# A change to a kernel

A Trainium2 kernel in Tile. Each change is traced through the code before it is run; then its result is given, and at the end why.

## The inputs

From the reference program:

~~~python
D_MODEL = 1024
BATCH = 1
SEQ = 512
DEPTH = 1
CONV_CH = D_MODEL // 2
CONV_WIDTH = 31
MLA_HEADS = 8
QK_NOPE = D_MODEL // 16
QK_ROPE = D_MODEL // 32
V_DIM = D_MODEL // 16
Q_LORA = 3 * D_MODEL // 8
KV_LORA = D_MODEL // 4
N_BRANCH = 2
IN_COLS = 2 * CONV_CH + Q_LORA + KV_LORA + QK_ROPE + N_BRANCH * D_MODEL
MEM_LEN = 256
X_HEADS = 4
X_HEAD_DIM = D_MODEL // 8
D_FF = 4 * D_MODEL
Q_BLOCK = 128
ROPE_THETA = 10000.0
EPS = 1e-6
CHUNK = 128
A_WIDTH = D_MODEL
A_GROUPS = 8
A_GROUP_DIM = A_WIDTH // A_GROUPS
N_HEADS = 16
HEAD_DIM = 64
B_WIDTH = N_HEADS * HEAD_DIM
DILATED_PATTERNS = ((128, 1), (512, 4), (2048, 16))
BLOCK = 128
N_BRANCHES = 2
NEG_INF = -1e30
IN_COLS_2 = 3 * A_WIDTH + 4 * B_WIDTH + N_BRANCHES * D_MODEL
_drawn_inputs = setup_inputs
def setup_inputs(seed=0):
    out = dict(first_inputs(seed))
    for name, value in second_inputs(seed + 1).items():
        if name != "x":
            out[name + "_2"] = value
    return out
def setup_inputs(seed=0):
    import zlib
    import numpy as np
    out = dict(_drawn_inputs(seed))
    spreads = {}
    factors = {'norm_mix_g': 6.6,
     'conv_b': 3.83,
     'conv_ln_g': 6.507,
     'conv_ln_b': 7.825,
     'q_norm_g': 8.0,
     'kv_norm_g': 8.0,
     'norm_xattn_g': 8.0,
     'norm_mem_g': 8.0,
     'norm_mlp_g': 8.065,
     'final_norm_g': 2.682,
     'b_s_2': 8.232,
     'g_v_2': 25.124}
    for name, (base, spread) in spreads.items():
        noise = np.random.default_rng([zlib.crc32(name.encode()), seed]).standard_normal(out[name].shape)
        drawn = base * np.exp(spread * noise) if base else spread * noise
        out[name] = __import__('jax').numpy.asarray(drawn.astype(out[name].dtype))
    for name, factor in factors.items():
        out[name] = (out[name] * factor).astype(out[name].dtype)
    return out
~~~

## The kernel

This version passes the check below. Parts that the changes do not touch are left out, as marked.

~~~python
import math
from contextlib import ExitStack
import numpy as np
import concourse.bass as bass
import concourse.tile as tile
from concourse import mybir
F32 = mybir.dt.float32
F32R = mybir.dt.float32r
I32 = mybir.dt.int32
AF = mybir.ActivationFunctionType
ALU = mybir.AluOpType
PSUM = bass.MemoryType.PSUM
P = 128
T = 512
NB = T // P
D = 1024
KT = D // P
MEM = 256
EPS = 1e-6
CAUSAL = [P, 2 * P, 3 * P, 4 * P]
NEG = -1.0e30
CONV_W = 31
LATE_GATES = 5
CO = [(0, 0, 0), (0, 0, 0), (0, 0, 2), (2, 2, 2)]
NP = 1
GB = [(n,) for n in range(8)]
XORD = "q0 s0 q1 s1 q2 s2 v o0 q3 s3 o1 o2 o3"
KN = (2, 4, 6, 7)
GT = [(1, 1, 0), (3, 0, 0), (0, 0, 0), (0, 0, 0)]
IN_ORDER = [(t[0], int(t[1])) for t in "l0 l1 g0 v0 g1 v1 g2 v2 g3 v3 l2 l3 l4".split()]
XN, QN = 0, 8
RN = 2
NW, WN = 4, 256
W0S, W1P = 2, 4
GELU_C = math.sqrt(2.0 / math.pi)
_COLS = {}
_ncol = 0
for _name, _n in (
    ("norm_mix_g", 8), ("conv_w", 4 * CONV_W), ("conv_b", 4), ("conv_ln_g", 4), ("conv_ln_b", 4),
    ("q_norm_g", 3), ("kv_norm_g", 2), ("norm_xattn_g", 8), ("norm_mem_g", 8), ("norm_mlp_g", 8),
    ("final_norm_g", 8), ("g_norm_2", 8), ("g_v_2", 8),
):
    _COLS[_name] = _ncol
    _ncol += _n
NCOLS = _ncol
C_IDENT, C_SEL, C_INVF, C_PHASE, C_BIAS, NCONST = 0, 128, 256, 257, 258, 258 + T
def f(ap):
    return ap.bitcast(F32)
class Kernel:
    def __init__(self, tc, io):
        self.tc, self.nc, self.io = tc, tc.nc, io
        self.heads = self.p_turn = 0
        self.due = []
    def gcol(self, name, i, n=1):
        c = _COLS[name] + i
        return self.gains[:, c:c + n]
    def weights(self, src, pieces=1, early=150):
        w, steps = self.weight_steps(src, pieces, early)
        for step in steps:
            step()
        return w
    def weight_steps(self, src, pieces, early):
        nc = self.nc
        raw = self.wraw.tile([P, 1024], F32, tag="wraw", name="wraw")
        hi = self.wsp.tile([P, 1024], F32R, tag="wh", name="wh")
        lo = self.wsp.tile([P, 1024], F32R, tag="wl", name="wl")
        n = 1024 // pieces
        def step(c):
            s = slice(c, c + n)
            with self.early(early):
                nc.sync.dma_start(out=raw[:, s], in_=src[:, s])
                nc.scalar.copy(hi[:, s], raw[:, s])
                nc.vector.tensor_sub(lo[:, s], raw[:, s], f(hi[:, s]))
        return (hi, lo), [lambda c=c: step(c) for c in range(0, 1024, n)]
    def defer(self, k, fn):
        self.due.append([k, fn])
    def tick(self):
        for d in self.due:
            d[0] -= 1
        while True:
            d = next((d for d in self.due if d[0] <= 0), None)
            if d is None:
                return
            self.due.remove(d)
            d[1]()
    def flush(self):
        while self.due:
            self.tick()
    def early(self, n):
        return self.tc.high_priority(offset=n)
    def late(self, n):
        return self.tc.high_priority(offset=-n)
    def mm3(self, out, st, mv, start, stop):
        mm = self.nc.tensor.matmul
        mm(out, st[0], mv[0], start=start, stop=False)
        mm(out, st[0], mv[1], start=False, stop=False)
        mm(out, st[1], mv[0], start=False, stop=stop)
    def ntile(self, ps, w, base, kts, x, stride=P, m=P, first=True, last=True):
        for i in range(kts):
            s = slice(base + i * stride, base + i * stride + m)
            self.mm3(ps, (w[0][:, s], w[1][:, s]), x[i], first and i == 0, last and i == kts - 1)
            self.tick()
    def ps_mm(self, name="mm"):
        return self.ps.tile([P, T], F32, tag="mm", name=name, bufs=3)
    def ps_s(self, name="s"):
        return self.ps.tile([P, T], F32, tag="s", name=name, bufs=2)
    def ps_t(self, name="pt"):
        return self.ps.tile([P, T], F32, tag="pt", name=name, bufs=2)
    def ps_o(self, name="o"):
        return self.ps.tile([P, T], F32, tag="o", name=name, bufs=1)
    def t1(self, name="t1", w=T):
        return self.tmp.tile([P, T], F32, tag="t1", name=name, bufs=3)[:, :w]
    def t2(self, name="t2", w=T):
        return self.tmp.tile([P, T], F32, tag="sq", name=name, bufs=2)[:, :w]
    def split(self, hi, lo, src):
        self.nc.scalar.copy(hi, src)
        self.nc.vector.tensor_sub(lo, src, f(hi))
    def split_scaled(self, hi, lo, src, g):
        self.nc.scalar.activation(hi, src, AF.Copy, scale=g)
        self.nc.vector.scalar_tensor_tensor(out=lo, in0=src, scalar=g, in1=f(hi), op0=ALU.mult, op1=ALU.subtract)
    def pairs(self, hi, lo, kts, w=T):
        return [(hi[:, k, :w], lo[:, k, :w]) for k in range(kts)]
    def col_sums(self, accs, w=T, bank=None):
        st = (bank or self.ps_s)("st")
        for b in range(w // P):
            for i, acc in enumerate(accs):
                self.nc.tensor.matmul(st[:, b:b + 1], acc[:, b * P:(b + 1) * P], self.ones[:, 0:1],
                                      start=i == 0, stop=i == len(accs) - 1)
        return st[:, :w // P]
    def rsqrt(self, st, n, name):
        k = st.shape[-1]
        v = self.tiny.tile([P, 4], F32, tag="v", name="v")
        self.nc.vector.tensor_scalar(v[:, :k], st, 1.0 / n, EPS, op0=ALU.mult, op1=ALU.add)
        r = self.tiny.tile([P, 4], F32, tag="r_" + name, name="r_" + name)
        self.nc.gpsimd.tensor_tensor(out=r[:, :k], in0=v[:, :k], in1=self.mhalf[:, :k], op=ALU.pow)
        return r[:, :k]
    def spread(self, r, bank=None):
        k = r.shape[-1]
        bc = (bank or self.ps_s)("bc")
        for b in range(k):
            self.nc.tensor.matmul(bc[:, b * P:(b + 1) * P], r[:, b:b + 1].to_broadcast([P, P]), self.ident, start=True, stop=True)
        return bc[:, :k * P]
    def square(self, src, scale=1.0, w=T):
        sq = self.t2("sq", w)
        self.nc.scalar.activation(sq, src, AF.Square, scale=scale)
        return sq
    def sum_sq(self, srcs, acc, w=T):
        self.nc.scalar.activation(acc, srcs[0], AF.Square)
        for src in srcs[1:-1]:
            self.nc.vector.tensor_add(acc, acc, self.square(src, w=w))
        self.nc.vector.tensor_add(acc, acc, self.square(srcs[-1], w=w))
        return [acc]
    def add_sq(self, acc, src, n, last, scale=1.0):
        if n == 0:
            self.nc.scalar.activation(acc, src, AF.Square, scale=scale)
        else:
            sq = self.square(src, scale)
            (self.nc.vector if n == last else self.nc.gpsimd).tensor_add(acc, acc, sq)
        return [acc]
    def sp_set(self, ap, widths):
        ends = np.cumsum([0] + widths)
        return [ap[:, a:b] for a, b in zip(ends, ends[1:])]
    def head_scores(self, parts, bias, causal, nk=T):
        nc = self.nc
        nm = self.tiny.tile([P, NB], F32, tag="nm", name="nm", bufs=4)
        ls = self.tiny.tile([P, NB], F32, tag="ls", name="ls", bufs=4)
        out = []
        buf = self.sp_bufs[self.heads % len(self.sp_bufs)]
        self.heads += 1
        for i in range(NB):
            n = (i + 1) * P if causal else nk
            q = slice(i * P, (i + 1) * P)
            s = self.ps_s()
            for c, (qp, kp) in enumerate(parts):
                nc.tensor.matmul(s[:, :n], qp[:, q], kp[:, :n], start=c == 0, stop=c == len(parts) - 1)
            sp = buf[i]
            b = bias[:, T - n:] if causal else bias[:, :n]
            nc.vector.tensor_tensor_reduce(out=sp, in0=s[:, :n], in1=b, scale=-1.0, scalar=3.0e38,
                                           op0=ALU.add, op1=ALU.min, accum_out=nm[:, i:i + 1])
            nc.scalar.activation(sp, sp, AF.Exp, bias=nm[:, i:i + 1], scale=-1.0, accum_out=ls[:, i:i + 1])
            out.append(sp)
            self.tick()
        rl = self.tiny.tile([P, NB], F32, tag="rl", name="rl", bufs=4)
        nc.vector.reciprocal(rl, ls)
        for i in range(NB):
            if i == 3:
                nc.scalar.activation(out[i], out[i], AF.Copy, scale=rl[:, i:i + 1])
            else:
                nc.vector.tensor_scalar_mul(out[i], out[i], rl[:, i:i + 1])
        return out
    def head_out(self, o, ps, v, causal, first=True, last=True):
        nc = self.nc
        nj = ps[-1].shape[-1] // P
        for j in range(nj):
            i0 = j if causal else 0
            w = T - i0 * P
            pt = self.ps_t()
            for i in range(i0, NB):
                nc.tensor.transpose(pt[:, (i - i0) * P:(i - i0 + 1) * P], ps[i][:, j * P:(j + 1) * P], self.ident)
            ph, pl = self.p_bufs[self.p_turn % len(self.p_bufs)]
            self.p_turn += 1
            vs = v(j)
            if len(vs) == 1 and vs[0].dtype == F32:
                nc.scalar.copy(ph[:, :w], pt[:, :w])
                nc.tensor.matmul(o[:, i0 * P:], vs[0], ph[:, :w], start=first and j == 0, stop=last and j == nj - 1)
                self.tick()
                continue
            self.split(ph[:, :w], pl[:, :w], pt[:, :w])
            for c, (vp, pp) in enumerate([(vp, ph) for vp in vs] + [(vs[0], pl)]):
                nc.tensor.matmul(o[:, i0 * P:], vp, pp[:, :w], start=first and j == 0 and c == 0,
                                 stop=last and j == nj - 1 and c == len(vs))
            self.tick()
    def build(self):
        nc, tc, io = self.nc, self.tc, self.io
        with ExitStack() as es:
            pool = lambda name, bufs=1, **kw: es.enter_context(tc.tile_pool(name=name, bufs=bufs, **kw))
            self.cp = pool("const")
            self.wraw = pool("wraw", 2)
            self.wsp = pool("wsp", 2)
            self.tmp = pool("tmp", 4)
            self.tiny = pool("tiny", 2)
            self.rp = pool("rp")
            self.ps = pool("ps", 1, space=PSUM)
            self.gains = self.cp.tile([P, NCOLS], F32, name="gains")
            nc.sync.dma_start(out=self.gains, in_=io["gains"])
            self.cst = self.cp.tile([P, NCONST], F32, name="cst")
            self.ident = self.cst[:, C_IDENT:C_IDENT + P]
            self.ones = self.cp.tile([P, 1], F32, name="ones")
            nc.vector.memset(self.ones, 1.0)
            self.mhalf = self.cp.tile([P, 4], F32, name="mhalf")
            nc.gpsimd.memset(self.mhalf, -0.5)
            self.hp = pool("h")
            with ExitStack() as e1:
                self.block1_front(e1)
                self.xattn_part(e1)
            with ExitStack() as e3:
                b2 = e3.enter_context(tc.tile_pool(name="b2", bufs=1))
                self.h4H = b2.tile([P, KT, T], F32R, name="h4H")
                self.h4L = b2.tile([P, KT, T], F32R, name="h4L")
                self.g12 = self.cp.tile([P, KT], F32, name="g12")
                cf, c2 = _COLS["final_norm_g"], _COLS["g_norm_2"]
                nc.vector.tensor_mul(self.g12, self.gains[:, cf:cf + KT], self.gains[:, c2:c2 + KT])
                with ExitStack() as e2:
                    self.mlp_part(e2)
                self.block2(e3)
    def block1_front(self, es_outer):
        nc, tc, io = self.nc, self.tc, self.io
        self.h = self.hp.tile([P, KT, T], F32, name="h")
        mg = es_outer.enter_context(tc.tile_pool(name="mg", bufs=1))
        self.mgH = mg.tile([P, KT, T], F32R, name="mgH")
        low = lambda name, dtype=F32R: mg.tile([P, KT, T], dtype, tag="low", name=name)
        self.low = low
        with ExitStack() as es:
            pool = lambda name, bufs=1, **kw: es.enter_context(tc.tile_pool(name=name, bufs=bufs, **kw))
            th = pool("thp").tile([P, 16, T], F32, name="th")
            f1 = pool("f1")
            cqH = f1.tile([P, 5, T], F32R, name="cqH")
            cqL = f1.tile([P, 5, T], F32R, name="cqL")
            keys = [[f1.tile([P, T], F32R, name=f"k{part}{a}") for part in "hl"] for a in range(2)]
            tabs = f1.tile([P, 3, T], F32, name="tabs")
            zc = f1.tile([P, 4, T], F32, tag="z", name="zc")
            self.f1 = f1
            warm = self.tiny.tile([P, 1], F32, tag="warm", name="warm")
            nc.scalar.copy(warm, self.ones)
            zero = self.tmp.tile([P, T], F32, tag="sq", name="zero", bufs=2)
            nc.vector.memset(zero, 0.0)
            for _ in range(NW):
                nc.tensor.matmul(self.ps_s("warm")[:, :WN], zero[:, :P], zero[:, :WN], start=True, stop=True)
            xH, xL, x = self.mgH, low("xL"), self.h
            w1, load1 = self.weight_steps(io["w_in"][1], W1P, 0)
            w0 = [lambda k, n=n: keys[k // 4][n][:, k % 4 * P:(k % 4 + 1) * P] for n in range(2)]
            raw0 = th[:, 14:16, :].rearrange("p k t -> p (k t)")
            w_next = None
            for k in range(KT):
                if k % W0S == 0:
                    s = slice(k * P, (k + W0S) * P)
                    nc.sync.dma_start(out=raw0[:, s], in_=io["w_in"][0][:, s])
                    hi, lo = [t[:, k % 4 * P:(k % 4 + W0S) * P] for t in keys[k // 4]]
                    self.split(hi, lo, raw0[:, s])
                nc.sync.dma_start(out=x[:, k, :], in_=io["xT"][:, k, :])
                self.split_scaled(xH[:, k, :], xL[:, k, :], x[:, k, :], self.gcol("norm_mix_g", k))
                if k * W1P % KT == 0:
                    load1[k * W1P // KT]()
            xs = self.pairs(xH, xL, KT)
            r = self.rp.tile([P, T], F32, tag="r", name="r")
            rh = self.rp.tile([P, T], F32, tag="rh", name="rh")
            with ExitStack() as ec:
                c1 = ec.enter_context(tc.tile_pool(name="c1", bufs=1))
                zp = f1.tile([P, 4, T + CONV_W - 1], F32, name="zp")
                nc.gpsimd.memset(zp[:, :, 0:CONV_W - 1], 0.0)
                def norm_latent(sqs, width, name):
                    st = self.tiny.tile([P, 4], F32, name="st" + name, bufs=1)
                    nc.vector.tensor_mul(st, self.col_sums(sqs), self.r_tok)
                    nc.vector.tensor_mul(st, st, self.r_tok)
                    rl = self.rsqrt(st, width, name)
                    nc.vector.tensor_mul(rl, rl, self.r_tok)
                    return rl
                taps = []
                def tap(i, j):
                    src = zp[:, i, j:j + T]
                    wj = self.gcol("conv_w", i * CONV_W + j)
                    if j == 0:
                        nc.scalar.activation(zc[:, i, :], src, AF.Identity, scale=wj, bias=self.gcol("conv_b", i))
                    else:
                        nc.vector.scalar_tensor_tensor(out=zc[:, i, :], in0=src, scalar=wj, in1=zc[:, i, :],
                                                       op0=ALU.mult, op1=ALU.add)
                def some_taps(n):
                    for _ in range(min(n, len(taps))):
                        tap(*taps.pop(0))
                def conv_gate(i, ps):
                    g = self.t1("g")
                    nc.vector.tensor_mul(g, ps, rh)
                    tgs[i] = c1.tile([P, T], F32, tag="tg", name="tg", bufs=2)
                    nc.scalar.activation(tgs[i], g, AF.Tanh)
                def conv_value(i, ps):
                    a = self.t1("a")
                    nc.vector.tensor_mul(a, ps, rh)
                    nc.vector.scalar_tensor_tensor(out=zp[:, i, CONV_W - 1:], in0=tgs[i], scalar=1.0, in1=a,
                                                   op0=ALU.add, op1=ALU.mult)
                    taps.extend((i, j) for j in range(CONV_W))
                tgs = {}
                cr = c1.tile([P, 2, T], F32, name="cr")
                def x_norm(sqs):
                    with self.early(500):
                        self.r_tok = self.rsqrt(self.col_sums(sqs), D, "f")
                        bc = self.spread(self.r_tok)
                        nc.scalar.mul(rh, bc, 0.5)
                        nc.scalar.copy(r, bc)
                def q_norm(sqs):
                    rl = norm_latent(sqs, 384, "q")
                    def go():
                        bc = self.spread(rl)
                        for a in range(2):
                            nc.vector.tensor_mul(tabs[:, a, :], tabs[:, a, :], bc)
                    self.defer(5, go)
                def kv_norm(sqs):
                    rl = norm_latent(sqs, 256, "kv")
                    def go():
                        bc = self.spread(rl)
                        for i in range(2):
                            c = cr[:, i, :]
                            nc.vector.tensor_mul(c, c, bc)
                            self.split_scaled(cqH[:, 3 + i, :], cqL[:, 3 + i, :], c, self.gcol("kv_norm_g", i))
                    self.defer(5, go)
                def k_rope(ps):
                    t = self.t1("kr")
                    nc.vector.tensor_mul(t, ps, r)
                    nc.vector.tensor_mul(t, t, tabs[:, 2, :])
                    tH = c1.tile([P, T], F32R, name="krtH")
                    tL = c1.tile([P, T], F32R, name="krtL")
                    self.split(tH, tL, t)
                    sel = c1.tile([P, P], F32R, name="selr")
                    nc.scalar.copy(sel, self.cst[:, C_SEL:C_SEL + P])
                    def go():
                        kp = self.ps_t("kp")
                        nc.tensor.matmul(kp, sel, tH, start=True, stop=False)
                        nc.tensor.matmul(kp, sel, tL, start=False, stop=True)
                        for (kh, kl), rows in zip(keys, (slice(64, P), slice(0, 64))):
                            self.split(kh[rows, :], kl[rows, :], kp[rows, :])
                    self.defer(6, go)
                def step(n):
                    nonlocal w_next, acc, sqs
                    if n < 2:
                        ps = ps01[n]
                    elif n < 30 - LATE_GATES:
                        w = w_next
                        if n < 29 - LATE_GATES:
                            w_next = self.weights(io["w_in"][n + 1], early=0 if n < 2 else 150)
                    else:
                        w = self.weights(io["w_in"][n])
                    if n >= 2:
                        ps = self.ps_mm()
                    if n == 0:
                        sqs = self.sum_sq([x[:, k, :] for k in range(KT)][::-1], self.rp.tile([P, T], F32, tag="acc", name="acc"))
                        self.defer(XN, lambda sqs=sqs: x_norm(sqs))
                    if n == RN:
                        nc.sync.dma_start(out=self.cst, in_=io["consts"])
                        self.rope_tables(tabs)
                    if n >= 2:
                        self.ntile(ps, w, 0, KT, xs)
                    kind, c = IN_ORDER[n] if n < 13 else ("", 0)
                    if kind == "g":
                        conv_gate(c, ps)
                    elif kind == "v":
                        conv_value(c, ps)
                    elif kind == "l":
                        name, i, last = ("q_norm_g", c, 2) if c < 3 else ("kv_norm_g", c - 3, 1)
                        if c < 3:
                            nc.scalar.activation(cqH[:, c, :], ps, AF.Copy, scale=self.gcol(name, i))
                        else:
                            nc.scalar.copy(cr[:, i, :], ps)
                        if i == 0:
                            acc = c1.tile([P, T], F32, tag="accl", name="accl", bufs=2)
                        sqs = self.add_sq(acc, ps, i, last)
                        if c < 3:
                            nc.vector.scalar_tensor_tensor(out=cqL[:, c, :], in0=ps, scalar=self.gcol(name, i), in1=f(cqH[:, c, :]),
                                                           op0=ALU.mult, op1=ALU.subtract)
                        if i == last:
                            self.defer(QN if c == 2 else 6, lambda fn=(q_norm if c == 2 else kv_norm), sqs=sqs: fn(sqs))
                    elif n == 13:
                        k_rope(ps)
                    else:
                        y = self.t1("y")
                        nc.vector.tensor_mul(y, ps, rh)
                        nc.scalar.activation(th[:, n - 14, :], y, AF.Tanh)
                    some_taps(5)
                acc = sqs = None
                ps01 = [self.ps_mm(), self.ps_mm()]
                for k in range(KT):
                    self.mm3(ps01[0], [wp(k) for wp in w0], xs[k], k == 0, k == KT - 1)
                    self.mm3(ps01[1], [wp[:, k * P:(k + 1) * P] for wp in w1], xs[k], k == 0, k == KT - 1)
                w_next = self.weights(io["w_in"][2], early=0)
                for n in range(30 - LATE_GATES):
                    step(n)
            self.att = pool("att")
            self.mla(th, cqH, cqL, keys, tabs, zc, [lambda n=n: step(n) for n in range(30 - LATE_GATES, 30)], lambda: some_taps(len(taps)))
    def rope_tables(self, tabs):
        nc, io = self.nc, self.io
        pi = self.tmp.tile([P, T], I32, tag="t1", name="posi", bufs=3)
        nc.sync.dma_start(out=pi, in_=io["pos"].to_broadcast([P, T]))
        pf = self.t1("posf")
        nc.scalar.copy(pf, pi)
        ang = self.t1("ang")
        nc.scalar.activation(ang, pf, AF.Copy, scale=self.cst[:, C_INVF:C_INVF + 1])
        k = self.t1("k")
        magic = 1.5 * 2.0 ** 23
        nc.vector.tensor_scalar(k, ang, 1.0 / (2 * math.pi), self.cst[:, C_PHASE:C_PHASE + 1], op0=ALU.mult, op1=ALU.add)
        nc.vector.tensor_scalar(k, k, magic, magic, op0=ALU.add, op1=ALU.subtract)
        c1 = 6.28125
        c2 = float(np.float32(np.round((2 * math.pi - c1) * 2.0 ** 20) / 2.0 ** 20))
        c3 = float(np.float32(2 * math.pi - c1 - c2))
        for c in (c1, c2, c3):
            nc.vector.scalar_tensor_tensor(out=ang, in0=k, scalar=-c, in1=ang, op0=ALU.mult, op1=ALU.add)
        ph = self.tiny.tile([P, 1], F32, name="ph")
        nc.vector.tensor_scalar_mul(ph, self.cst[:, C_PHASE:C_PHASE + 1], 2 * math.pi)
        nc.vector.tensor_scalar(ang, ang, ph, 3.1415925, op0=ALU.add, op1=ALU.min)
        nc.vector.tensor_scalar_max(ang, ang, -3.1415925)
        nc.scalar.activation(tabs[:, 2, :], ang, AF.Sin)
        warm = self.tiny.tile([P, 1], F32, name="warm")
        nc.scalar.activation(warm, tabs[:, 2, 0:1], AF.Tanh)
        sc = 96.0 ** -0.5
        nc.vector.memset(tabs[0:64, 0, :], sc)
        nc.scalar.mul(tabs[64:128, 0, :], tabs[64:128, 2, :], sc)
        nc.scalar.mul(tabs[0:64, 1, :], tabs[0:64, 2, :], sc)
        nc.vector.memset(tabs[64:128, 1, :], sc)
    def conv_norm(self, zc, yH, yL):
        nc = self.nc
        lnh = self.tiny.tile([P, 8], F32, name="lnh", bufs=1)
        c0 = _COLS["conv_ln_g"]
        nc.vector.tensor_scalar_mul(lnh, self.gains[:, c0:c0 + 8], 0.5)
        zs = [zc[:, i, :] for i in range(4)]
        a = self.t2("zsum")
        nc.vector.tensor_add(a, zs[0], zs[1])
        nc.vector.tensor_add(a, a, zs[2])
        nc.vector.tensor_add(a, a, zs[3])
        def mean():
            m = self.tiny.tile([P, 4], F32, tag="mean", name="mean")
            nc.vector.tensor_scalar_mul(m, self.col_sums([a], bank=self.ps_mm), 1.0 / 512)
            self.defer(4, lambda: center(m))
        def center(m):
            bc = self.spread(m, self.ps_mm)
            acc = self.rp.tile([P, T], F32, tag="acc", name="acc")
            for i, z in enumerate(zs):
                nc.vector.tensor_sub(z, z, bc)
                sqs = self.add_sq(acc, z, i, 3)
            self.defer(9, lambda: var(sqs))
        def var(sqs):
            rs = self.rsqrt(self.col_sums(sqs, bank=self.ps_mm), 512, "ln")
            self.defer(4, lambda: norm(rs))
        def norm(rs):
            bc = self.spread(rs, self.ps_mm)
            for i, z in enumerate(zs):
                nc.vector.tensor_mul(z, z, bc)
                t = self.t2("lt")
                nc.scalar.activation(t, z, AF.Tanh, scale=lnh[:, i:i + 1], bias=lnh[:, 4 + i:5 + i])
                nc.scalar.activation(z, z, AF.Identity, scale=lnh[:, i:i + 1], bias=lnh[:, 4 + i:5 + i])
                nc.vector.scalar_tensor_tensor(out=z, in0=t, scalar=1.0, in1=z, op0=ALU.add, op1=ALU.mult)
        def parts():
            for i, z in enumerate(zs):
                self.split(yH[:, i, :], yL[:, i, :], z)
        self.defer(4, mean)
        return parts
    def v_pads(self):
        pads = []
        for i in range(2):
            t = self.att.tile([P, NB, 3, 64], F32, name=f"vp{i}")
            self.nc.gpsimd.memset(t[:, :, 1, :], 0.0)
            pads.append(t)
        return pads
    def fill_pad(self, pad, v, p):
        src = v[:, :, p * P:(p + 1) * P].rearrange("q b (a x) -> q b a x", a=2)
        self.nc.scalar.copy(pad[:, :, 0:3:2, :], src)
    def pad_of(self, pad, a):
        def get(j):
            return [pad[:, j].rearrange("q a x -> q (a x)")[:, a * 64:a * 64 + P]]
        return get
    def v_parts(self):
        return [self.att.tile([P, NB, 2, 2, 64], F32R, name=f"vp{i}") for i in range(2)]
    def fill_v(self, vp, v, p):
        src = v[:, :, p * P:(p + 1) * P].rearrange("q b (a x) -> q b a x", a=2)
        self.split(vp[:, :, :, 0, :], vp[:, :, :, 1, :], src)
    def v_of(self, vp, a):
        def get(j):
            return [vp[:, j, a, :, :].rearrange("q h x -> q (h x)")]
        return get
    def fold(self, o, a):
        rows, other = (slice(0, 64), slice(64, P))[::1 - 2 * a]
        t = self.att.tile([P, T], F32, tag="fold", name="fold", bufs=2)[rows, :]
        self.nc.scalar.copy(t, o[other, :])
        self.nc.vector.tensor_add(t, o[rows, :], t)
        return t
    def from_heads(self, wname, os, fn):
        ws = [self.weights(self.io[wname][n2]) for n2 in range(2)]
        pss = [self.ps_mm() for n in range(3)]
        for n in range(3):
            self.ntile(pss[n], ws[n // 2], (n % 2) * 512, 3, os[:3], last=False)
        for n in range(3):
            self.ntile(pss[n], ws[n // 2], (n % 2) * 512 + 3 * P, 1, os[3:], first=False)
            fn(n, pss[n])
        for n in range(3, KT):
            w = ws[1] if n == 3 else w
            if n > 3 and n % 2 == 0:
                w = self.weights(self.io[wname][n // 2])
            ps = self.ps_mm()
            self.ntile(ps, w, (n % 2) * 512, 4, os)
            fn(n, ps)
    def mla(self, th, cqH, cqL, keys, tabs, zc, gates, last_taps):
        nc, tc, io = self.nc, self.tc, self.io
        att = self.att
        lat_q = self.pairs(cqH, cqL, 3)
        lat_kv = [(cqH[:, 3 + k, :], cqL[:, 3 + k, :]) for k in range(2)]
        oH = att.tile([P, 4, T], F32R, name="oH")
        oL = att.tile([P, 4, T], F32R, name="oL")
        vraw = self.h[:, 0:4, :]
        yH, yL = self.mgH[:, 0:4, :], self.mgH[:, 4:8, :]
        spare = self.h[:, 4:8, :].rearrange("p k t -> p (k t)")
        def buffers(tiles):
            self.sp_bufs = [self.sp_set(spare[:, :1280], CAUSAL), self.sp_set(spare[:, 1280:], CAUSAL[:3]) + [tiles[0]]]
            self.p_bufs = [(t, None) for t in tiles[1:]]
        buffers([th[:, i, :] for i in (13, 14, 15)])
        w = self.weights(io["w_uv"])
        for b in range(NB):
            ps = self.ps_mm()
            for k in range(2):
                s = slice(b * P, (b + 1) * P)
                m = slice(k * T, (k + 1) * T)
                self.mm3(ps, (lat_kv[k][0][:, s], lat_kv[k][1][:, s]), (w[0][:, m], w[1][:, m]), k == 0, k == 1)
                self.tick()
            nc.scalar.copy(vraw[:, b, :], ps)
        pads = self.v_pads()
        bias = self.cst[:, C_BIAS:C_BIAS + T]
        def project(p):
            w = self.weights(io["w_uqk"][p])
# ... lines 554 to 559 left out
            for a in range(2):
# ... lines 561 to 564 left out
                qh = att.tile([P, T], F32R, tag="qh", name="qh", bufs=2)
                ql = att.tile([P, T], F32R, tag="ql", name="ql", bufs=2)
# ... lines 567 to 569 left out
        def scores(p, a, qs):
            (qh, ql), (kh, kl) = qs[a], keys[a]
            return self.head_scores([(qh, kh), (qh, kl), (ql, kh)], bias, True)
        def conv_out(n, w):
            ps = self.ps_mm()
            self.ntile(ps, w, (n % 2) * 512, 4, self.pairs(yH, yL, 4))
            nc.vector.scalar_tensor_tensor(out=th[:, n, :], in0=th[:, n, :], scalar=1.0, in1=ps, op0=ALU.add, op1=ALU.mult)
        def conv_outs(n):
            nonlocal out_w, n_out
            for _ in range(n):
                if n_out % 2 == 0:
                    out_w = self.weights(io["w_conv_out"][n_out // 2])
                conv_out(n_out, out_w)
                n_out += 1
        out_w, n_out = None, 0
        qs = project(0)
        def more(p, i):
            for _ in range(GT[p][i]):
                gates.pop(0)()
            conv_outs(CO[p][i])
# ... lines 590 to 611 left out
        for k in range(0, KT, 4):
            nc.sync.dma_start(out=self.h[:, k:k + 4, :], in_=io["xT"][:, k:k + 4, :])
        os = self.pairs(oH, oL, 4)
        self.mgL = self.low("mgL")
        def merge(n, ps):
            m = self.t1("m")
            nc.vector.scalar_tensor_tensor(out=m, in0=th[:, 8 + n, :], scalar=1.0, in1=ps, op0=ALU.add, op1=ALU.mult)
            nc.vector.tensor_add(m, m, th[:, n, :])
            self.split(self.mgH[:, n, :], self.mgL[:, n, :], m)
        self.from_heads("w_mla_out", os, merge)
    def xattn_part(self, es_outer):
        nc, tc, io = self.nc, self.tc, self.io
        h = self.h
        with ExitStack() as es:
            x2 = es.enter_context(tc.tile_pool(name="hg2", bufs=1))
            hgH = x2.tile([P, KT, T], F32R, name="hgH")
            hgL = x2.tile([P, KT, T], F32R, name="hgL")
            x2 = es.enter_context(tc.tile_pool(name="att2", bufs=1))
            qH, qL = self.mgH[:, 4:8, :], self.mgL[:, 4:8, :]
            self.p_bufs = [[x2.tile([P, T], F32R, name=f"p{part}{i}") for part in "hl"] for i in range(4)]
            self.sp_bufs = [self.sp_set(x2.tile([P, NB * MEM], F32, name=f"sp{i}"), [MEM] * NB) for i in range(3)]
            x2 = es.enter_context(tc.tile_pool(name="x2", bufs=1))
            me = x2.tile([P, KT, MEM], F32, name="me")
            meH = x2.tile([P, KT, MEM], F32R, name="meH")
            meL = x2.tile([P, KT, MEM], F32R, name="meL")
            rm = x2.tile([P, MEM], F32, name="rm")
            kxH = x2.tile([P, 4, MEM], F32R, name="kxH")
            kxL = x2.tile([P, 4, MEM], F32R, name="kxL")
            vxH = x2.tile([P, 2, T], F32R, name="vxH")
            vxL = x2.tile([P, 2, T], F32R, name="vxL")
            warm = self.tiny.tile([P, 1], F32, tag="warm", name="warm")
            nc.scalar.copy(warm, self.ones)
            zero = self.cst[:, C_BIAS:C_BIAS + MEM]
            nc.sync.dma_start(out=me, in_=io["memT"])
            acc = self.rp.tile([P, T], F32, tag="rh", name="accm")
            for k in range(KT):
                self.split_scaled(meH[:, k, :], meL[:, k, :], me[:, k, :], self.gcol("norm_mem_g", k))
            sqs = self.sum_sq([me[:, k, :] for k in range(KT)], acc[:, :MEM], MEM)
            def mem_norm(sqs=sqs):
                self.rm_tok = self.rsqrt(self.col_sums(sqs, MEM), D, "m")
                self.defer(8, lambda: nc.scalar.copy(rm, self.spread(self.rm_tok)))
            self.defer(12, mem_norm)
            mes = self.pairs(meH, meL, KT, MEM)
            def keys(n):
                w = self.weights(io["w_xk"][n])
                ps = self.ps_mm()[:, :MEM]
                self.ntile(ps, w, 0, KT, mes)
                t = self.t1("kx", MEM)
                nc.vector.tensor_mul(t, ps, rm)
                self.split(kxH[:, n, :], kxL[:, n, :], t)
            def values():
                pss = [self.ps_mm() for _ in range(2)]
                for c in range(4):
                    w = self.weights(io["w_xv"][c])
                    for b in range(2):
                        for kk in range(2):
                            k = 2 * c + kk
                            s, m = slice(b * P, (b + 1) * P), slice(kk * T, (kk + 1) * T)
                            self.mm3(pss[b], (meH[:, k, s], meL[:, k, s]), (w[0][:, m], w[1][:, m]), k == 0, k == KT - 1)
                for b in range(2):
                    self.split_scaled(vxH[:, b, :], vxL[:, b, :], pss[b], self.rm_tok[:, b:b + 1])
            acc = self.rp.tile([P, T], F32, tag="acc", name="acc")
            mgs = self.pairs(self.mgH, self.mgL, KT)
            for n in range(KT):
# ... lines 676 to 680 left out
                self.split_scaled(hgH[:, n, :], hgL[:, n, :], hn, self.gcol("norm_xattn_g", n))
                sqs = self.add_sq(acc, hn, n, KT - 1)
                if n in KN:
                    keys(KN.index(n))
            r = self.rp.tile([P, T], F32, tag="r", name="r")
            nc.scalar.mul(r, self.spread(self.rsqrt(self.col_sums(sqs), D, "x")), 128.0 ** -0.5)
            hgs = self.pairs(hgH, hgL, KT)
            oxH = self.mgH[:, 0:4, :]
            oxL = self.mgL[:, 0:4, :]
            def query(n):
                w = self.weights(io["w_xq"][n])
                ps = self.ps_mm()
                self.ntile(ps, w, 0, KT, hgs)
                t = self.t1("qx")
                nc.vector.tensor_mul(t, ps, r)
                self.split(qH[:, n, :], qL[:, n, :], t)
            def scores(n):
                qh, ql, kh, kl = (x[:, n, :] for x in (qH, qL, kxH, kxL))
                return self.head_scores([(qh, kh), (qh, kl), (ql, kh)], zero, False, MEM)
# ... lines 700 to 713 left out
            acc = self.rp.tile([P, T], F32, tag="acc", name="acc")
            def residual(n, ps):
                nc.vector.tensor_add(h[:, n, :], h[:, n, :], ps)
                self.sqs = self.add_sq(acc, h[:, n, :], n, KT - 1)
            self.from_heads("w_xo", oxs, residual)
    def x_out(self, n, pr, vxH, vxL, oxH, oxL):
        o = self.ps_o()
        s = slice(n * P, (n + 1) * P)
        self.head_out(o, pr, lambda j: (vxH[:, j, s], vxL[:, j, s]), False)
        self.split(oxH[:, n, :], oxL[:, n, :], o)
    def mlp_part(self, es):
        nc, tc, io = self.nc, self.tc, self.io
        h = self.h
        x3 = es.enter_context(tc.tile_pool(name="x3", bufs=1))
        hgH = x3.tile([P, KT, T], F32R, name="h3H")
        hgL = x3.tile([P, KT, T], F32R, name="h3L")
        hidH = x3.tile([P, 16, T], F32R, name="hidH")
        hidL = x3.tile([P, 16, T], F32R, name="hidL")
        for k in range(KT):
            self.split_scaled(hgH[:, k, :], hgL[:, k, :], h[:, k, :], self.gcol("norm_mlp_g", k))
        r2 = self.rp.tile([P, T], F32, tag="r", name="r")
        nc.scalar.activation(r2, self.spread(self.rsqrt(self.col_sums(self.sqs), D, "x")), AF.Square)
        hgs = self.pairs(hgH, hgL, KT)
        hids = self.pairs(hidH, hidL, 16)
        acc1 = self.rp.tile([P, T], F32, tag="acc", name="acc")
        acc2 = self.rp.tile([P, T], F32, tag="rh", name="acc2")
# ... lines 740 to 762 left out
    def block2(self, es):
        nc, tc, io = self.nc, self.tc, self.io
        h = self.h
        pool = lambda name, bufs=1, e=es: e.enter_context(tc.tile_pool(name=name, bufs=bufs))
        yb = pool("yb")
        hgH = yb.tile([P, KT, T], F32R, name="hnH")
        hgL = yb.tile([P, KT, T], F32R, name="hnL")
        r1 = self.rsqrt(self.col_sums(self.sqs1), D, "h")
        st2 = self.tiny.tile([P, 4], F32, name="st2")
# ... lines 772 to 774 left out
        rt = self.tiny.tile([P, 4], F32, name="rt", bufs=1)
        nc.vector.tensor_mul(rt, r1, r2)
        r = self.rp.tile([P, T], F32, tag="r", name="r")
# ... lines 778 to 783 left out
        def token_major(wname, half, banks, hgH=hgH, hgL=hgL):
            pss = banks()
            for c in range(4):
                w = self.weights(io[wname][half, c])
                for b in range(NB):
                    for kk in range(2):
                        k = 2 * c + kk
                        s, m = slice(b * P, (b + 1) * P), slice(kk * T, (kk + 1) * T)
                        self.mm3(pss[b], (hgH[:, k, s], hgL[:, k, s]), (w[0][:, m], w[1][:, m]), k == 0, k == KT - 1)
            return pss
        banks0 = lambda: [self.ps_mm(), self.ps_mm(), self.ps_t(), self.ps_t()]
        banks1 = lambda: [self.ps_mm(), self.ps_s(), self.ps_s(), self.ps_o()]
        with ExitStack() as ea:
            self.att = att = ea.enter_context(tc.tile_pool(name="att3", bufs=1))
            v = att.tile([P, NB, D], F32, name="v")
            self.p_bufs = [[att.tile([P, T], F32R, name=f"p{part}{i}") for part in "hl"] for i in range(3)]
            self.sp_bufs = [self.sp_set(att.tile([P, 1280], F32, name=f"sp{i}"), CAUSAL) for i in range(2)]
            x1 = es.enter_context(tc.tile_pool(name="x1", bufs=1, space=bass.MemoryType.DRAM)).tile([NB, P, D], F32, name="x1")
            for k in range(KT):
                nc.vector.tensor_scalar_mul(h[:, k, :], h[:, k, :], self.gcol("final_norm_g", k))
            def residual(half, b, bank):
                ps = bank("x1p")
                for q in range(4):
                    nc.tensor.transpose(ps[:, q * P:(q + 1) * P], h[:, 4 * half + q, b * P:(b + 1) * P], self.ident)
                t = self.t1("x1t")
                nc.scalar.activation(t, ps, AF.Copy, scale=r1[:, b:b + 1])
                nc.sync.dma_start(out=x1[b, :, half * T:(half + 1) * T], in_=t)
            for half, banks in ((0, banks0), (1, banks1)):
                pss = token_major("w_v", half, banks, self.h4H, self.h4L)
# ... lines 813 to 820 left out
            def project(wname, p):
                w = self.weights(io[wname][p])
                ps = self.ps_mm()
                self.ntile(ps, w, 0, KT, hgs)
                return ps
            def queries(p):
                t = project("w_q", p)
                ql = att.tile([P, T], F32R, tag="ql", name="ql", bufs=2)
                parts = []
                for a, (rows, other) in enumerate((halves, halves[::-1])):
                    qq = att.tile([P, T], F32R, tag=f"qq{a}", name="qq", bufs=2)
                    nc.scalar.mul(qq[rows, :], t[rows, :], 0.125)
                    nc.vector.scalar_tensor_tensor(out=ql[rows, :], in0=t[rows, :], scalar=0.125, in1=f(qq[rows, :]),
                                                   op0=ALU.mult, op1=ALU.subtract)
                    nc.scalar.mul(qq[other, :], t[rows, :], 0.125)
                    parts.append((qq, ql[rows, :]))
                return parts
            def keys(p):
                t = project("w_k", p)
                parts = []
                for a, (rows, other) in enumerate((halves, halves[::-1])):
                    kk = att.tile([P, T], F32R, tag=f"kk{a}", name="kk", bufs=2)
                    nc.scalar.copy(kk[rows, :], t[rows, :])
                    nc.vector.tensor_sub(kk[other, :], t[rows, :], f(kk[rows, :]))
                    parts.append((kk, kk[rows, :]))
                self.fill_v(pads[p % 2], v, p)
                return parts
            def scores(p, a, qk):
                bias = att.tile([P, T], F32, tag="bias", name="bias", bufs=2)
                nc.sync.dma_start(out=bias, in_=io["bias2"][2 * p + a])
                return self.head_scores(list(zip(qk[0][a], qk[1][a])), bias, True)
            def gate(p):
                w = self.weights(io["w_bgate"][p])
                ps = self.ps_mm()
                self.ntile(ps, w, 0, KT, hgs)
                y2 = att.tile([P, T], F32, tag="y2", name="y2", bufs=2)
                t = self.t1("tb")
                nc.scalar.activation(t, ps, AF.Tanh, scale=0.5)
                nc.vector.scalar_tensor_tensor(out=y2, in0=t, scalar=1.0, in1=ps, op0=ALU.add, op1=ALU.mult)
                return y2
            def out(p, a, pr, y2):
                o = self.ps_o()
                self.head_out(o, pr, self.v_of(pads[p % 2], a), True)
                y = y2[halves[a], :]
                nc.vector.scalar_tensor_tensor(out=y, in0=y, scalar=0.5, in1=self.fold(o, a), op0=ALU.mult, op1=ALU.mult)
            def branch_gate(gname, n, t):
                w = self.weights(io[gname][n])
                ps = self.ps_mm()
                self.ntile(ps, w, 0, KT, hgs)
                nc.scalar.activation(t, ps, AF.Tanh, scale=0.5)
# ... lines 871 to 893 left out
    def block2_back(self, es, x1, hgs, yb, token_major, banks0, banks1, branch_gate, av0):
        nc, tc, io = self.nc, self.tc, self.io
        h = self.h
        ybH, ybL = yb
        ga = es.enter_context(tc.tile_pool(name="ga", bufs=1))
        vnH = ga.tile([P, NB, D], F32R, name="vnH")
        vnL = ga.tile([P, NB, D], F32R, name="vnL")
        mb = h
        gel = ga.tile([P, NB, D], F32, name="gel")
        ssv = ga.tile([P, NB, 2], F32, name="ssv")
        ws = ga.tile([P, 8, 2, P], F32R, name="ws")
        bs = ga.tile([P, 8, P], F32, name="bs")
# ... lines 906 to 911 left out
        def gelu(out, y, c):
            u = self.t1("u")
            nc.scalar.activation(u, y, AF.Square)
            nc.vector.tensor_scalar(u, u, c * c * 0.044715, 1.0, op0=ALU.mult, op1=ALU.add)
            nc.vector.tensor_mul(u, u, y)
            nc.scalar.activation(u, u, AF.Tanh, scale=c * GELU_C)
            nc.vector.scalar_tensor_tensor(out=out, in0=u, scalar=1.0, in1=y, op0=ALU.add, op1=ALU.mult)
        def gated(n, gname, wname, srcs, out):
            if gname == "w_gb":
                t = h[:, n, :]
            else:
                t = ga.tile([P, T], F32, tag="t2", name="t2", bufs=2)
                branch_gate(gname, n, t)
            w = self.weights(io[wname][n])
            ps = self.ps_mm()
            self.ntile(ps, w, 0, KT, srcs)
            nc.vector.scalar_tensor_tensor(out=out, in0=t, scalar=1.0, in1=ps, op0=ALU.add, op1=ALU.mult)
# ... lines 929 to 937 left out
        sv = self.tiny.tile([P, NB], F32, name="sv")
# ... lines 939 to 946 left out
        for g in range(8):
            parts = []
            for wname in ("w_au", "w_agate"):
# ... lines 950 to 952 left out
                y2 = ga.tile([P, T], F32, tag="y2" + wname, name="y2", bufs=2)
# ... lines 954 to 985 left out
        for b in range(NB):
            nc.sync.dma_start(out=y[:, b, :], in_=x1[b])
        gf = ga.tile([P, D], F32, name="gf")
        nc.sync.dma_start(out=gf, in_=io["g_final_row"].to_broadcast([P, D]))
        ss = ga.tile([P, NB, 2], F32, name="ss")
        def half_block(half, b, ps):
            yb_ = y[:, b, half * T:(half + 1) * T]
            nc.vector.scalar_tensor_tensor(out=yb_, in0=ps, scalar=0.5, in1=yb_, op0=ALU.mult, op1=ALU.add)
            nc.scalar.activation(self.t2("sq"), yb_, AF.Square, accum_out=ss[:, b, half:half + 1])
            if half == 0:
                nc.vector.tensor_mul(yb_, yb_, gf[:, :T])
        def products(ps, b, cs, ws):
            for c in cs:
                for kk in range(2):
                    k = 2 * c + kk
                    s, m = slice(b * P, (b + 1) * P), slice(kk * T, (kk + 1) * T)
                    self.mm3(ps, (mH[:, k, s], mL[:, k, s]), (ws[c][0][:, m], ws[c][1][:, m]), k == 0, k == KT - 1)
        for half, banks in ((0, banks0), (1, banks1)):
            pss = banks()
            for cs in ((0,), (1,), (2, 3)):
                ws = {c: self.weights(io["w_out2"][half, c]) for c in cs}
                for b in range(NB):
                    products(pss[b], b, cs, ws)
                    if cs[-1] == 3:
                        half_block(half, b, pss[b])
                        if half == 1:
                            sv = self.tiny.tile([P, 1], F32, tag="sv1", name="sv1")
# ... lines 1013 to 1016 left out
                            nc.vector.scalar_tensor_tensor(out=y1, in0=y1, scalar=r, in1=gf[:, T:], op0=ALU.mult, op1=ALU.mult)
                            nc.sync.dma_start(out=io["out"][b, :, :T], in_=y0)
                            nc.sync.dma_start(out=io["out"][b, :, T:], in_=y1)
def _tiles(w, nb=P):
    k, n = w.shape
    return np.ascontiguousarray(w.reshape(k // P, P, n // nb, nb).transpose(2, 1, 0, 3)).reshape(n // nb, P, -1)
def _pairs_of(t):
    n, p, c = t.shape
    return np.ascontiguousarray(t.reshape(n // 2, 2, p, c).transpose(0, 2, 1, 3)).reshape(n // 2, p, 2 * c)
def _moving(w):
    k = w.shape[0]
    return np.ascontiguousarray(w.reshape(k // 256, 2, P, T).transpose(0, 2, 1, 3)).reshape(k // 256, P, 2 * T)
def _feat(v):
    return np.asarray(v).reshape(-1, P).T
def _layout(inp):
# ... lines 1032 to 1093 left out
    c[:, C_BIAS:C_BIAS + T] = np.where(dist >= 0, 0.0, NEG)
    a["consts"] = c
    slopes = (2.0 ** (-8.0 * np.arange(1, 17) / 16)).astype(np.float32)
    count = (dist <= 128).astype(int) + (dist % 4 == 0) + (dist % 16 == 0)
# ... lines 1098 to 1101 left out
def kernel(**inputs):
    import concourse.bacc as bacc
    from concourse.bass_utils import run_bass_kernel_spmd
    arrays = _layout(inputs)
    nc = bacc.Bacc("TRN2", target_bir_lowering=False, num_devices=1)
    io = {k: nc.dram_tensor(k + "_dram", v.shape, mybir.dt.from_np(v.dtype), kind="ExternalInput").ap() for k, v in arrays.items()}
    io["out"] = nc.dram_tensor("out_dram", (NB, P, D), F32, kind="ExternalOutput").ap()
    with tile.TileContext(nc, schedule_with_timeline_sim=True) as tc:
        Kernel(tc, io).build()
    r = run_bass_kernel_spmd(nc, [{k + "_dram": v for k, v in arrays.items()}], core_ids=[0])
    got = r.results[0]["out_dram"]
    return np.asarray(got).reshape(1, T, D)
~~~

## The check

Each version is built for the chip and then run in the instruction-level simulator with its race detector on. The run must end, and the outputs must be finite and agree with the reference within bounds. A version can fail by a data race, a semaphore race, a deadlock, NaN or inf, wrong values, a read of memory that it has not written, or a refusal by the build. The simulator fills memory that was never written with NaN and refuses most reads of bytes that still belong to an earlier tile. Tile gives a tile its slot at its first write; tiles of one tag take their slots in the order in which the code first writes them, while other ready work may be reordered; a deadlock over slots is found when the kernel is built. The race detector takes semaphore waits and drains, with what follows from them, as order. Queue order serves between TensorE's matmuls and transposes, except in the row-tile case below; on another engine it does not order a compute instruction's write after an earlier compute instruction's read, whatever the distance. It also counts as data races, when nothing orders them, two engines on one PSUM bank and 32-partition quadrant, reads included; two matmuls from different row tiles of one tiling mode into one bank and quadrant; and two Pool instructions in which different Q7 cores both read or both write the same 16 partitions, the cores being counted from each operand's start partition. A wait on an engine's compute instruction covers its earlier compute instructions. Most reads of SBUF or PSUM bytes last written under another tensor's name are refused, padding included.

## Change 1, to the kernel above

~~~diff
--- before.py
+++ after.py
@@ -28,8 +28,9 @@
 KN = (2, 4, 6, 7)
 GT = [(1, 1, 0), (3, 0, 0), (0, 0, 0), (0, 0, 0)]
 IN_ORDER = [(t[0], int(t[1])) for t in "l0 l1 g0 v0 g1 v1 g2 v2 g3 v3 l2 l3 l4".split()]
-XN, QN = 0, 8
-RN = 2
+XN, QN = 8, 8
+RN = 1
+EN = 0
 NW, WN = 4, 256
 W0S, W1P = 2, 4
 GELU_C = math.sqrt(2.0 / math.pi)
@@ -371,10 +372,11 @@
                     if n >= 2:
                         ps = self.ps_mm()
                     if n == 0:
-                        sqs = self.sum_sq([x[:, k, :] for k in range(KT)][::-1], self.rp.tile([P, T], F32, tag="acc", name="acc"))
+                        with self.early(EN):
+                            sqs = self.sum_sq([x[:, k, :] for k in range(KT)], self.rp.tile([P, T], F32, tag="acc", name="acc"))
                         self.defer(XN, lambda sqs=sqs: x_norm(sqs))
+                        nc.sync.dma_start(out=self.cst, in_=io["consts"])
                     if n == RN:
-                        nc.sync.dma_start(out=self.cst, in_=io["consts"])
                         self.rope_tables(tabs)
                     if n >= 2:
                         self.ntile(ps, w, 0, KT, xs)
~~~

### Trace

1. The diff, hunk by hunk.
- Constants: `XN` goes from 0 to 8, `RN` from 2 to 1, and `EN = 0` is new. `XN` is the tick count before `x_norm`, which writes `self.r_tok`, `rh` and `r` and uses PSUM tag "s". `RN` is the step that calls `rope_tables`.
- Step 0: `sum_sq` runs inside `self.early(0)` and takes `x[:, k, :]` in the order 0..7 instead of 7..0. It touches tag "acc" of `rp` and tag "sq" of `tmp`.
- The load of `self.cst` moves from step `RN` to step 0, after the `defer`.

2. Where ticks come from. `tick` is called in `ntile`, once per k, and also in `head_scores`, `head_out` and the value loop of `mla`. The `ps01` loop calls `mm3` directly and does not tick. Steps 0 and 1 skip `ntile` (`if n >= 2`). The first ticks come in step 2, where `self.ntile(ps, w, 0, KT, xs)` gives 8 of them.

3. When `x_norm` is traced. Step 0 appends `[8, fn]` to `self.due`. In step 2 the count falls 7, 6, ..., 0 over trips i = 0..7. At i = 7 the test `d[0] <= 0` holds and `x_norm` runs, after the last `mm3` and still inside `ntile`. With `XN = 0` it ran at i = 0, where the count reached -1. The call stays in step 2, seven trips later.

4. Does anything read `rh`, `r` or `self.r_tok` before that point? `IN_ORDER` begins l0, l1, g0.
- Steps 0 and 1 are kind "l" with c = 0 and c = 1. They write `cqH`, `cqL` and "accl" from `ps` and the gains only.
- In both, `i == last` is false (last = 2), so nothing is deferred.
- Step 2 is g0. `nc.vector.tensor_mul(g, ps, rh)` in `conv_gate` is traced after `ntile` returns, hence after `nc.scalar.mul(rh, bc, 0.5)`.
- `r` is first read in `k_rope` (n = 13). `r_tok` is first read in `norm_latent`, deferred from n = 10.
A count of 9 would have missed, but 8 lands on the last tick. The write of `rh` precedes its first read in trace order.

5. The `sqs` that `x_norm` receives. Step 0 later rebinds `sqs = self.add_sq(acc, ps, i, last)`, but `lambda sqs=sqs` has already bound the "acc" list. The next tile of tag "acc" is made in `conv_norm`, long after `col_sums` has read this one.

6. Order of the squares. `srcs[0]` is now k = 0, squared straight into `acc`. k = 1..6 are added by the loop and k = 7 by the last line. All eight terms are present, all loaded by the earlier `for k in range(KT)` DMAs. Only the fp32 rounding order differs. Each "sq" tile is released by its own `tensor_add`, so two slots rotate without waiting on anything later.

7. Who writes `self.cst` before its first read? The DMA is now in step 0. Both come after it in the trace, and Tile places the waits. The tile lives in the "const" pool with its own name, so the earlier write waits for no slot.

8. `rope_tables` in step 1 and the three "t1" slots.
- `posi` takes slot A, `posf` B and `ang` C. `k` needs a fourth.
- `posi` is released by `nc.scalar.copy(pf, pi)`, which does not depend on `k`, so `k` takes A.
- No "t1" tile exists before step 1. The next is `g` in step 2, which finds B free once `ang` has been written from `pf`.
- `tabs` belongs to `f1`, and its readers in `q_norm` and `k_rope` come later.
- The "warm" tag has 2 bufs and two tiles.
The first writes keep the order posi, posf, ang, k, g.

9. PSUM slots and a possible cycle. Tag "mm" has 3 bufs: `ps01[0]`, `ps01[1]` and step 2's tile. The first two are released by the reads of steps 0 and 1, which need nothing from `x_norm`. Step 2's tile is released by `conv_gate`, which needs `rh`. `rh` needs "st" and "bc" from tag "s" (2 bufs), whose four earlier "warm" tiles have no readers. `x_norm` needs no "mm" or "t1" slot, so the chain has no cycle. `bc` is read only by ScalarE (`mul`, `copy`) after TensorE writes it, and `st` only by VectorE. No new pair of engines meets on a bank.

10. Operands and space. No instruction gets a new engine, dtype or shape, and no tile is added. `early(0)` passes `offset=0`, a priority setting that leaves the data dependencies as they are. The lines left out of `mla` run after step 24 and are not reached by the moved code.

11. Weighing. No fault was found in the printed lines. The riskiest access is the read of `rh` in `conv_gate` at step 2. It is closed by the eighth `self.tick()` in `ntile`, which fires `x_norm` just before it. The remaining risks are a slot deadlock from the altered schedule, for which steps 8 and 9 show no cycle, and the rounding order of one sum. The version is expected to pass.

Verdict before the run: it passes the check (chance of passing: 90 in 100).

### Result

The version passed the check.

## Why change 1 passed

A near version read memory that it had not written, or went out of bounds:

~~~text
RuntimeError: Attempt to read data for sbuf tensor cst_78 (id: 7) accessed memory that's uninitialized
~~~

From that version to this one:

~~~diff
--- before.py
+++ after.py
@@ -30,5 +30,6 @@
 IN_ORDER = [(t[0], int(t[1])) for t in "l0 l1 g0 v0 g1 v1 g2 v2 g3 v3 l2 l3 l4".split()]
 XN, QN = 8, 8
-RN = 3
+RN = 1
+EN = 0
 NW, WN = 4, 256
 W0S, W1P = 2, 4
@@ -372,8 +373,9 @@
                         ps = self.ps_mm()
                     if n == 0:
-                        sqs = self.sum_sq([x[:, k, :] for k in range(KT)][::-1], self.rp.tile([P, T], F32, tag="acc", name="acc"))
+                        with self.early(EN):
+                            sqs = self.sum_sq([x[:, k, :] for k in range(KT)], self.rp.tile([P, T], F32, tag="acc", name="acc"))
                         self.defer(XN, lambda sqs=sqs: x_norm(sqs))
+                        nc.sync.dma_start(out=self.cst, in_=io["consts"])
                     if n == RN:
-                        nc.sync.dma_start(out=self.cst, in_=io["consts"])
                         self.rope_tables(tabs)
                     if n >= 2:
~~~

The exposed place is the first read of `self.cst`. `self.ident` is a slice of it, and `spread` passes `self.ident` to a matmul inside `x_norm`. With `XN = 8`, the eight ticks of `ntile` in step 2 bring the count to 0, so `x_norm` is traced at the end of step 2.

The deciding rule comes from the code and the message: the DMA that fills `self.cst` must be traced before any reader, or the read meets unwritten bytes.

In the near version `nc.sync.dma_start(out=self.cst, in_=io["consts"])` stood under `if n == RN:` with `RN = 3`, one step after `x_norm`. The message names `cst_78` but not the reader; the only read of `self.cst` traced before that load is the matmul in `spread`. The original kernel had the same line under the same test. There `RN = 2` placed it ahead of the `ntile` call of step 2.

This version loads `self.cst` under `if n == 0:`, before `rope_tables` in step 1 and `spread` in step 2, whatever `RN` is.

The other tight place is `rh`. The eighth tick writes it just before `conv_gate` reads it. A count of 9 would trace the read first (not run). The pass is a simulator result; the chip was not run.

The trace in hindsight. Step 7 decided it, with steps 3 and 4 closing `rh`. Step 11 ranked `rh` as riskiest, while the near run failed on `cst`.

Step 4 says "`r_tok` is first read in `norm_latent`"; the first read is `self.spread(self.r_tok)` inside `x_norm`, right after its write. Step 8 says the "warm" tag has "two tiles"; `xattn_part` makes a third. Neither error changes the outcome.

Step 5's "long after" rests on the left-out call of `conv_norm`. Step 10's reading of `offset=0` was a guess about the builder. The pass settles both doubts of step 11 for this check: no slot deadlock, and the reordered sum stays within bounds.

To carry over. When a change shifts step indices or defer counts, count the ticks to find where each deferred function is traced. Then check that every tile it reads, aliases such as `self.ident` included, is written earlier in the trace.
